# A change to a kernel

A Trainium2 kernel in raw Bass. Each change is traced through the code before it is run; then its result is given, and at the end why.

## The inputs

From the reference program:

~~~python
D_MODEL = 1024
BATCH = 1
SEQ = 256
DEPTH = 1
DEC_BATCH = 8
DEC_SEQ = 4
PAST_LEN = 2048
PAGE_SIZE = 128
D_MIX = D_MODEL
GLA_WIDTH = D_MIX // 2
GLA_HEADS = 4
GLA_DV = GLA_WIDTH // GLA_HEADS
GLA_KDIM = GLA_WIDTH // 2
GLA_DK = GLA_KDIM // GLA_HEADS
GLA_LOWRANK = 16
GLA_NORMALIZER = 16.0
HGRN_WIDTH = D_MIX - GLA_WIDTH
HGRN_EXPAND = 128
HGRN_HEADS = HGRN_WIDTH // HGRN_EXPAND
HGRN_DK = HGRN_EXPAND
HGRN_FDIM = HGRN_HEADS * HGRN_DK
HGRN_DV = HGRN_WIDTH // HGRN_HEADS
D_IN = 2 * GLA_KDIM + 2 * GLA_WIDTH + GLA_LOWRANK + 2 * HGRN_FDIM + 2 * HGRN_WIDTH
CHUNK = 64
N_EXPERTS = 32
TOP_K = 4
D_FF = D_MODEL
SWIGLU_LIMIT = 7.0
SWIGLU_ALPHA = 1.702
MOE_BLOCK = 128
PLE_DIM = 256
EPS = 1e-6
kernel_name = 'hymba_gla_hgrn2_moe_ple_step'
_drawn_inputs = setup_inputs
def setup_inputs(seed: int = 0) -> dict:
    key = jax.random.key(seed)
    ks = jax.random.split(key, 25)
    f32 = jnp.float32
    def nrm(k, shape, scale):
        return jax.random.normal(k, shape, f32) * scale
    return {
        'x_prompt': nrm(ks[0], (BATCH, SEQ, D_MODEL), 1.0),
        'x_sample': nrm(ks[1], (DEC_BATCH, DEC_SEQ, D_MODEL), 1.0),
        'p_prompt': nrm(ks[2], (DEPTH, BATCH, SEQ, PLE_DIM), 1.0),
        'p_sample': nrm(ks[3], (DEPTH, DEC_BATCH, DEC_SEQ, PLE_DIM), 1.0),
        'state_gla': nrm(ks[4], (DEPTH, DEC_BATCH, GLA_HEADS, GLA_DK, GLA_DV), 0.5),
        'state_hgrn': nrm(ks[5], (DEPTH, DEC_BATCH, HGRN_HEADS, HGRN_DK, HGRN_DV), 0.5),
        'g_mix': 1.0 + nrm(ks[6], (DEPTH, D_MODEL), 0.1),
        'w_in': nrm(ks[7], (DEPTH, D_MODEL, D_IN), D_MODEL ** -0.5),
        'w_gk2': nrm(ks[8], (DEPTH, GLA_LOWRANK, GLA_KDIM), GLA_LOWRANK ** -0.5),
        'b_gk2': nrm(ks[9], (DEPTH, GLA_KDIM), 0.1),
        'gn_gla': 1.0 + nrm(ks[10], (DEPTH, GLA_DV), 0.1),
        'lb_logits': nrm(ks[11], (DEPTH + 1, HGRN_FDIM), 0.1),
        'gn_hgrn': 1.0 + nrm(ks[12], (DEPTH, HGRN_DV), 0.1),
        'w_out': nrm(ks[13], (DEPTH, D_MIX, D_MODEL), D_MIX ** -0.5),
        'g_ffn': 1.0 + nrm(ks[14], (DEPTH, D_MODEL), 0.1),
        'w_router': nrm(ks[15], (DEPTH, D_MODEL, N_EXPERTS), D_MODEL ** -0.5),
        'b_router': nrm(ks[16], (DEPTH, N_EXPERTS), 0.01),
        'w_gu': nrm(ks[17], (DEPTH, N_EXPERTS, D_MODEL, 2 * D_FF), D_MODEL ** -0.5),
        'b_gu': nrm(ks[18], (DEPTH, N_EXPERTS, 2 * D_FF), 0.02),
        'w_dn': nrm(ks[19], (DEPTH, N_EXPERTS, D_FF, D_MODEL), D_FF ** -0.5),
        'b_dn': nrm(ks[20], (DEPTH, N_EXPERTS, D_MODEL), 0.02),
        'g_ple': 1.0 + nrm(ks[21], (DEPTH, D_MODEL), 0.1),
        'w_ple_gate': nrm(ks[22], (DEPTH, D_MODEL, D_MODEL), D_MODEL ** -0.5),
        'w_ple_proj': nrm(ks[23], (DEPTH, PLE_DIM, D_MODEL), PLE_DIM ** -0.5),
        'g_final': 1.0 + nrm(ks[24], (D_MODEL,), 0.1),
    }
def setup_inputs(seed=0):
    import zlib
    import numpy as np
    out = dict(_drawn_inputs(seed))
    spreads = {}
    factors = {'b_gu': 6.013, 'b_dn': 6.925, 'g_ple': 3.56}
    for name, (base, spread) in spreads.items():
        noise = np.random.default_rng([zlib.crc32(name.encode()), seed]).standard_normal(out[name].shape)
        drawn = base * np.exp(spread * noise) if base else spread * noise
        out[name] = __import__('jax').numpy.asarray(drawn.astype(out[name].dtype))
    for name, factor in factors.items():
        out[name] = (out[name] * factor).astype(out[name].dtype)
    return out
~~~

## The kernel

This version passes the check below. Parts that the changes do not touch are left out, as marked.

~~~python
from contextlib import ExitStack
import concourse.bass as bass
from concourse import mybir
F32 = mybir.dt.float32
I32 = mybir.dt.int32
U32 = mybir.dt.uint32
ALU = mybir.AluOpType
ACT = mybir.ActivationFunctionType
AX_X = mybir.AxisListType.X
P = 128
BANK = 512
EPS = 1e-6
SLOTS = 64
# ... lines 14 to 17 left out
class Links:
    def __init__(self, eng, sem, base=0):
        self.eng, self.sem, self.base, self.n = eng, sem, base, 0
    def add(self, ins):
        self.n += 1
        ins.then_inc(self.sem, 1)
    def wait(self):
        self.eng.wait_ge(self.sem, self.base + self.n)
def build(nc, io, out):
    D = io["x_prompt"].shape[2]
    L = io["x_prompt"].shape[1]
    SB, SL = io["x_sample"].shape[:2]
    S = SB * SL
    T = L + S
    E = io["w_router"].shape[2]
# ... lines 33 to 37 left out
    KD = D // P
    KF = FF // P
    TT = L // P
    NT = TT + 1
# ... lines 42 to 49 left out
    tiles = [(t * P, P) for t in range(TT)] + [(L, S)]
# ... lines 51 to 60 left out
    NG = len(group_cols)
    Z_Q1, Z_K1, Z_Q2, Z_F2, Z_V, Z_I2, Z_G1, Z_G2 = 0, 2, 4, 8, 12, 16, 20, 24
    NZ = NG * G
    WSLOTS = 4
    UNITS = KD + KF // 2
    UCOLS = 2 * FF
    assert 2 * FF == 2 * D
    with ExitStack() as ctx:
        def sb(name, shape, dt=F32):
            return ctx.enter_context(nc.sbuf_tensor(name, shape, dt))
        def sem(name):
            return ctx.enter_context(nc.semaphore(name))
        ring = sb("ring", [P, UNITS * UCOLS])
# ... lines 74 to 115 left out
        y2 = [blk[:, (4 + 2 * i) * bc:(6 + 2 * i) * bc] for i in range(2)]
        assert 8 * bc <= WSLOTS * KD * P and KF == KD and bc == BANK == D // 2 == FF // 2
        tok = sb("tok", [P, NT, D])
        hT = sb("hT", [P, KD, T])
        aT = sb("aT", [P, KD, T])
# ... lines 121 to 134 left out
        squares = tok[:].rearrange("p t d -> p (t d)")[:, 0:KD * T].rearrange("p (c t) -> p c t", t=T)
        pgt = blk[:, 0:2 * T].rearrange("p (i t) -> p i t", t=T)
        fin = blk[:, 2 * T:(2 + KD) * T].rearrange("p (c t) -> p c t", t=T)
# ... lines 138 to 141 left out
        rcol = sb("rcol", [P, NT])
        rinv = sb("rinv", [P, T])
        lnbuf = sb("lnbuf", [P, T])
        ident = sb("ident", [P, P])
        ones = sb("ones", [P, P])
# ... lines 147 to 154 left out
        eps = sb("eps", [P, 1])
# ... lines 156 to 189 left out
        ps = ctx.enter_context(nc.psum_tensor("ps", [P, 8, BANK], F32))
# ... lines 191 to 208 left out
        sq_ready = sem("sq_ready")
        ss_ready = sem("ss_ready")
        act_link = sem("act_link")
        rinv_ready = sem("rinv_ready")
# ... lines 213 to 218 left out
        w_loaded = [sem(f"w_loaded{i}") for i in range(WSLOTS)]
# ... lines 220 to 261 left out
        rc_done = sem("rc_done")
        rc_copied = sem("rc_copied")
# ... lines 264 to 266 left out
        xg_ready = sem("xg_ready")
        pg_scaled = sem("pg_scaled")
        h3_ready = sem("h3_ready")
        fin_ready = sem("fin_ready")
# ... lines 271 to 280 left out
        u_used = sem("u_used")
# ... lines 282 to 291 left out
        hid_ready = sem("hid_ready")
        hT_done = sem("hT_done")
        hT_copied = sem("hT_copied")
        yr_copied = sem("yr_copied")
        st_done = sem("st_done")
# ... lines 297 to 302 stand in the diff
        ov_xT_done = sem("ov_xT_done")
        ov_xT_copied = sem("ov_xT_copied")
        ov_gu_done = sem("ov_gu_done")
        ov_gate = sem("ov_gate")
        ov_chain = sem("ov_chain")
        ov_sig = sem("ov_sig")
        ov_hid = sem("ov_hid")
        ov_hT_done = sem("ov_hT_done")
        ov_hT_copied = sem("ov_hT_copied")
        ov_y_done = sem("ov_y_done")
        ov_y_copied = sem("ov_y_copied")
        ov_st_done = sem("ov_st_done")
# ... lines 315 to 321 stand in the diff
        out_stored = sem("out_stored")
        block = ctx.enter_context(nc.Block())
        LOOP_G = 5
# ... lines 325 to 331 stand in the diff
        PAIRS_E = E // 2
        CB_ALL = (PAIRS_E - 1) * (KD // 2)
        U_ALL = E * UNITS
        def unit_src(e, c):
# ... lines 336 to 339 left out
        def unit_dst(c):
            v = ring[:, c * UCOLS:(c + 1) * UCOLS]
# ... lines 342 to 345 left out
        def overflow_blocks(eng, most, body, after=None):
            n = eng.alloc_register(f"blocks_{eng.engine.name}")
            eng.reg_mov(n, 0)
            with eng.If(most > SLOTS):
# ... lines 350 to 358 left out
        def _(sp):
            cols = [(io["w_in"], c0 + j * P) for c0 in group_cols for j in range(G)]
            cols += [(io["w_out"], j * P) for j in range(KD)]
            def load_cols(i):
                w, c0 = cols[i]
                if i >= WSLOTS:
                    last = i - WSLOTS
                    if last < NZ:
                        sp.wait_ge(z_done, last + 1)
                    else:
                        sp.wait_ge(h_done, last - NZ + 1)
                sp.dma_start(wst[:, i % WSLOTS], w[0, :, c0:c0 + P].rearrange("(c p) n -> p c n", p=P)) \
                    .then_inc(w_loaded[i % WSLOTS], 16)
# ... lines 372 to 375 left out
            def load_state(u):
                sp.dma_start(states[u], state_dram(io["state_gla"], io["state_hgrn"], u)).then_inc(state_loaded[u], 16)
# ... lines 378 to 382 left out
            sp.wait_ge(att_done, HEADS)
# ... lines 384 to 387 left out
            sp.wait_ge(s_ready, 1)
            sp.dma_start(out[2][0, 0].rearrange("(u h) k v -> (h k) u v", h=2), s_hist[:, 0:PAIRS, NCH - 1, :]) \
                .then_inc(sp_stored, 16)
            sp.dma_start(out[3][0, 0].rearrange("h k v -> k h v"), s_hist[:, PAIRS:KU, NCH - 1, :]).then_inc(sp_stored, 16)
            for h in range(HEADS):
                if h in LATE_HEADS:
                    load_cols(NZ + LATE_HEADS.index(h))
                if h >= GH or h % 2 == 1:
                    u = h // 2 if h < GH else h - GH + PAIRS
                    sp.wait_ge(su_used, h + 1)
                    sp.dma_start(state_dram(out[4], out[5], u), states[u]).then_inc(s0_stored, 16)
            sp.wait_ge(su_done, HEADS)
            sp.dma_start(b_dn[0:E, :], io["b_dn"][0]).then_inc(bdn_loaded, 16)
            sp.wait_ge(o_ready, HEADS)
            sp.wait_ge(sp_stored, 16 * 2)
            sp.wait_ge(s0_stored, 16 * KU)
            for c in range(UNITS):
                if c < KD - WSLOTS:
                    load_cols(NZ + WSLOTS + c)
                sp.dma_start(unit_dst(c), unit_src(0, c)).then_inc(u_loaded[c], 16)
            for e in range(1, E):
                for c in range(UNITS):
                    sp.wait_ge(u_used, (e - 1) * UNITS + c + 1)
                    sp.dma_start(unit_dst(c), unit_src(e, c)).then_inc(u_loaded[c], 16)
            most = most_rows(sp)
            def load_block(n, e, j):
                sp.wait_ge(u_used, U_ALL)
                sp.wait_ge(ov_sel, n * 2 + 1)
                for c in range(UNITS):
                    sp.dma_start(unit_dst(c), unit_src(e, c)).then_inc(u_loaded[c], 16)
            def reload_last(n):
                sp.wait_ge(ov_added, n * KD)
                sp.dma_start(unit_dst(UNITS - 1), unit_src(E - 1, UNITS - 1)).then_inc(u_loaded[UNITS - 1], 16)
            overflow_blocks(sp, most, load_block, reload_last)
            for c in range(KD // 2):
# ... lines 423 to 435 stand in the diff
            lk.add(pool.memset(ident[:], 0.0))
            lk.add(pool.memset(ones[:], 1.0))
            lk.add(pool.memset(reset[:], 1.0))
            lk.add(pool.memset(maskf, 1.0))
            lk.add(pool.memset(seqmask[:], 1.0))
            lk.add(pool.memset(eps[:], EPS))
            lk.add(pool.memset(bgu[:], 0.0))
            lk.add(pool.iota(iota_i, pattern=[[1, BLOCKS * SLOTS]], base=1, channel_multiplier=0))
            lk.wait()
            pool.affine_select(out=ident[:], in_=ident[:], compare_op=ALU.not_equal, fill=1.0, base=0,
                               pattern=[[-1, P]], channel_multiplier=1).then_inc(consts_ready, 1)
            pool.dma_start(bgu[0:E, :], io["b_gu"][0]).then_inc(bgu_loaded, 16)
            pool.affine_select(out=upper[:], in_=ones[:], compare_op=ALU.is_gt, fill=0.0, base=0,
                               pattern=[[1, P]], channel_multiplier=-1).then_inc(consts_ready, 1)
            pool.memset(reset[:, 0:L].rearrange("p (n c) -> p n c", c=CHUNK)[:, :, 0:1], 0.0).then_inc(consts_ready, 1)
            pool.memset(reset[:, L:T].rearrange("p (n c) -> p n c", c=SL)[:, :, 0:1], 0.0).then_inc(consts_ready, 1)
            lk.add(pool.affine_select(out=maskf, in_=maskf, compare_op=ALU.is_ge, fill=0.0, base=0,
                                      pattern=[[1, P + 32]], channel_multiplier=-1))
            lk.wait()
# ... lines 455 to 457 left out
            lk.wait()
# ... lines 459 to 462 left out
            lk.wait()
# ... lines 464 to 466 left out
            for j in range(4):
                pool.dma_start(smask[j * S:(j + 1) * S, :], seqmask[:]).then_inc(smask_loaded, 16)
# ... lines 469 to 480 left out
            for h in range(HEADS):
# ... lines 482 to 485 left out
                pool.tensor_tensor(vmask[0:S, h % 2], tok[0:S, TT, h * P:(h + 1) * P].unsqueeze(1).to_broadcast([S, SB, P]),
                                   seqmask[0:S, :].unsqueeze(2).to_broadcast([S, SB, P]), ALU.mult).then_inc(vm_ready, 1)
            pool.wait_ge(ss_ready, 2)
            pool.memset(tok[32:64, TT, :], 0.0).then_inc(tok_zeroed, 1)
            pool.wait_ge(tok_zeroed, 1)
            pool.memset(tok[64:P, TT, :], 0.0).then_inc(tok_zeroed, 1)
        @block.scalar
        def _(act):
            lk = Links(act, act_link)
            act.dma_start(tok[:, 0:TT, :], io["x_prompt"][0].rearrange("(t p) d -> p t d", p=P)).then_inc(x_loaded, 16)
            act.dma_start(tok[0:S, TT, :], io["x_sample"].rearrange("b l d -> (b l) d")).then_inc(x_loaded, 16)
# ... lines 497 to 506 left out
            act.dma_start(b_rt[:], io["b_router"][0:1, :].to_broadcast([P, E])).then_inc(small_loaded, 16)
            act.dma_start(p_tok[:, 0:TT, :], io["p_prompt"][0, 0].rearrange("(t p) d -> p t d", p=P)).then_inc(ple_loaded, 16)
            act.dma_start(p_tok[0:S, TT, :], io["p_sample"][0].rearrange("b l d -> (b l) d")).then_inc(ple_loaded, 16)
            act.dma_start(w_pp[:], io["w_ple_proj"][0].rearrange("(c p) n -> p c n", p=P)).then_inc(ple_loaded, 16)
            for c in range(0, KD, 2):
# ... lines 512 to 517 stand in the diff
                lk.wait()
                act.activation(rinv[to], lnbuf[to], ACT.Exp, scale=-0.5).then_inc(rinv_ready, 1)
            act.wait_ge(xT_copied_v, KD // 2)
            act.wait_ge(xT_copied_a, KD // 2)
            act.activation(squares, hT[:], ACT.Square).then_inc(sq_ready, 1)
            act.wait_ge(consts_ready, 11)
            inv_rms(0)
            act.wait_ge(lb_ready, 1)
            act.activation(lbt[:, 1:3], lbt[:, 1:3], ACT.Exp).then_inc(lb_exp, 1)
            act.wait_ge(r1_done, 1)
            act.copy(r1T[:], ps[0:RANK, 7, 0:T]).then_inc(r1_copied, 1)
            act.wait_ge(gs_bias, 1)
            lk.add(act.activation(gs[:, 2], gs[:, 1], ACT.Exp, scale=-1.0))
            lk.wait()
            act.activation(gs[:, 2], gs[:, 2], ACT.Ln, bias=ones[:, 0:1], scale=1.0).then_inc(gs_exp, 1)
            def copy_groups(g0, g1):
                with act.Fori(g0, g1) as g:
                    for j in range(G):
                        act.wait_ge(z_done, g * G + (j + 1))
                        act.copy(z[:, bass.ds(g * G + j, 1), :], ps[:, j:j + 1, 0:T]).then_inc(z_copied, 1)
# ... lines 538 to 543 left out
            act.activation(lam[:, PAIRS:KU, :], lam[:, PAIRS:KU, :], ACT.Ln).then_inc(lnf_ready, 1)
            act.wait_ge(cum_ready, 1)
            act.activation(e_b, cum, ACT.Exp).then_inc(e_ready, 1)
            act.wait_ge(d1_ready, 1)
            act.activation(e_q, lam, ACT.Exp).then_inc(e_ready, 1)
            act.activation(e_k, lam, ACT.Exp, scale=-1.0).then_inc(e_ready, 1)
            copy_groups(3, 4)
            act.wait_ge(d3_ready, 1)
            act.activation(e_end, lam, ACT.Exp).then_inc(e_ready, 1)
# ... lines 553 to 555 left out
            def copy_late(i, bank):
                act.wait_ge(z_done, LATE + i + 1)
                act.copy(z[:, LATE + i, :], ps[:, bank, 0:T]).then_inc(z_copied, 1)
# ... lines 559 to 563 left out
            def heads_rinv(i):
# ... lines 565 to 567 left out
                lk.wait()
                act.activation(a, a, ACT.Exp, scale=-0.5).then_inc(orinv_ready, 1)
            for h in range(HEADS):
                act.wait_ge(o_done, h + 1)
                act.copy(o_raw[:, h, :], ps[:, 4, 0:T]).then_inc(o_copied, 1)
# ... lines 573 to 581 left out
            for c in range(KD):
                act.wait_ge(h_ready, c + 1)
                act.activation(squares[:, c, :], hT[:, c, :], ACT.Square).then_inc(sq_ready, 1)
            inv_rms(1)
            act.wait_ge(rc_done, 1)
            act.copy(rcol[:, 0:TT], ps[:, 1, 0:TT * P:P]).then_inc(rc_copied, 1)
            act.copy(rcol[0:S, TT:NT], ps[0:S, 1, TT * P:TT * P + 1]).then_inc(rc_copied, 1)
            act.wait_ge(rc_copied, 2)
            for t, (t0, n) in enumerate(tiles):
                act.wait_ge(xn_done, t + 1)
                act.activation(tok[0:n, t, :], ps[0:n, 2 + 2 * t:4 + 2 * t, :].rearrange("p b n -> p (b n)"), ACT.Copy,
                               scale=rcol[0:n, t:t + 1]).then_inc(xn_copied, 1)
            act.wait_ge(pk_ready, 1)
            act.activation(pk[:], pk[:], ACT.Exp).then_inc(pk_exp, 1)
            act.wait_ge(gateT_done, 1)
            act.copy(gateT[0:E, :], ps[0:E, 0, 0:T]).then_inc(gateT_copied, 1)
            def copy_gathered(g, j):
                act.wait_ge(xg_done, QUAD * g + j + 1)
                bank = XG_BANK[j] if g == 0 else 2
                act.copy(xsT[g % 2][:, 2 * j:2 * j + 2].rearrange("p c x s -> p (c x s)"), ps[:, bank, :]).then_inc(xs_copied, 1)
# ... lines 602 to 608 stand in the diff
            for e in range(E):
                if e:
                    copy_rows(e - 1)
                act.wait_ge(gate_ready, e + 1)
                act.activation(sbuf, gbuf, ACT.Sigmoid, scale=SWIGLU_ALPHA).then_inc(sigm_ready, 1)
                act.wait_ge(hT_done, e + 1)
                act.copy(hidT, ps[:, 3, :]).then_inc(hT_copied, 1)
                if e + QUAD < E:
                    copy_gathered(e // QUAD + 1, e % QUAD)
                if e % 2 == 1:
                    act.wait_ge(st_done, e // 2 + 1)
                    act.copy(selT[:], ps[:, 3, 0:T]).then_inc(st_copied, 1)
                if e < KD:
                    act.wait_ge(pp_done, e + 1)
                    act.copy(acc[:, e, :], ps[:, 4, 0:T]).then_inc(pp_copied, 1)
            copy_rows(E - 1)
            most = most_rows(act)
            def extra_block(n, e, j):
                act.wait_ge(ov_xs_done, n + 1)
                act.copy(xrow, ps[:, 2, :]).then_inc(ov_xs_copied, 1)
                act.wait_ge(ov_xT_done, n + 1)
                act.copy(xsel, ps[:, 3, :]).then_inc(ov_xT_copied, 1)
                act.wait_ge(ov_gate, n + 1)
                act.activation(sbuf, gbuf, ACT.Sigmoid, scale=SWIGLU_ALPHA).then_inc(ov_sig, 1)
                act.wait_ge(ov_hT_done, n + 1)
                act.copy(hidT, ps[:, 4, :]).then_inc(ov_hT_copied, 1)
                act.wait_ge(ov_st_done, n + 1)
                act.copy(selT1, ps[:, 4, 0:T]).then_inc(ov_st_copied, 1)
                act.wait_ge(ov_y_done, n + 1)
                act.copy(yrow, ps[:, 5, :]).then_inc(ov_y_copied, 1)
                act.wait_ge(ov_added, n * KD + KD)
            overflow_blocks(act, most, extra_block)
            for c in range(KD // 2):
# ... lines 642 to 647 stand in the diff
                if c:
                    act.wait_ge(h3_ready, c)
# ... lines 650 to 663 stand in the diff
                return pe.matmul(o, lhsT, rhs, start=start, stop=stop, skip_group_check=True)
            pe.wait_ge(consts_ready, 2)
            pe.wait_ge(x_loaded, 32)
            for c in range(KD):
                for t, (t0, n) in enumerate(tiles):
                    ins = pe.transpose(ps[:, c, t0:t0 + n], tok[0:n, t, c * P:(c + 1) * P], ident[0:n, 0:n])
# ... lines 670 to 672 left out
            pe.transpose(ps[:, 1, 0:NV], vec_rows[:], ident[0:NV, 0:NV]).then_inc(vec_done, 1)
            def project_chunk(j, a):
                for c in range(KD):
                    if a is acc and j == 0:
                        pe.wait_ge(xg0_ready, c + 1)
                    ins = mm(ps[:, j, 0:T], wst[:, j, c, :], a[:, c, :], c == 0, c == KD - 1)
# ... lines 679 to 681 left out
            for j in range(G):
                pe.wait_ge(w_loaded[j], 16)
                project_chunk(j, acc)
                if j == 0:
                    pe.wait_ge(sq_ready, 1)
                    for c in range(KD):
                        ins = mm(ps[:, SUM_BANK[0], 0:T], ones[:], squares[:, c, :], c == 0, c == KD - 1)
                    ins.then_inc(ss_ready, 1)
                if j == G - 2:
                    pe.wait_ge(r1w_loaded, 32)
                    pe.wait_ge(norm_ready, KD)
                    pe.wait_ge(rinv_ready, 1)
# ... lines 694 to 700 left out
            with pe.Fori(1, LOOP_G) as g:
                for j in range(G):
                    pe.wait_ge(w_loaded[j], 16 * (g + 1))
# ... lines 704 to 712 left out
            def project_late(i, bank):
                pe.wait_ge(w_loaded[i % G], 16 * (LOOP_G + i // G + 1))
# ... lines 715 to 774 left out
            def head_sums(h):
# ... lines 776 to 780 left out
                mm(ps[:, h % 4, 0:T], ones[:], osq[:, h, :], True, True).then_inc(oss_ready, 1)
# ... lines 782 to 851 left out
            def rinv_columns(bank):
                for t, (t0, n) in enumerate(tiles):
                    ins = pe.transpose(ps[0:n, bank, t * P:t * P + E], rinv[0:E, t0:t0 + n], ident[0:E, 0:E])
                ins.then_inc(rc_done, 1)
            rinv_columns(1)
            pe.wait_ge(memb_ready, 1)
            pe.wait_ge(rc_copied, 2)
# ... lines 859 to 898 left out
            def combine_half(p, half):
                pe.wait_ge(yr_copied, 4 * p + 4)
                pe.wait_ge(st_copied, p + 1)
                if 4 * p + 2 * half:
                    pe.wait_ge(rows_added, 4 * p + 2 * half)
                if half:
                    pe.wait_ge(yr_copied, 4 * p + 6)
# ... lines 906 to 909 left out
            def bias(e):
# ... lines 911 to 913 left out
            def gate_up(e, c):
# ... lines 915 to 921 left out
                ins.then_inc(u_used, 1)
            for c in range(4):
                gather_chunk(0, c)
            for e in range(E):
# ... lines 926 to 945 left out
                if e:
                    pe.wait_ge(yr_copied, 2 * e)
                if e >= 2:
                    pe.wait_ge(rows_added, 2 * (e - 2) + 1)
                for c in range(KF // 2):
                    pe.wait_ge(u_loaded[KD + c], 16 * e + 16)
                    for k in range(2):
                        kc = 2 * c + k
                        x0 = (kc % (KF // 2)) * P + (kc // (KF // 2)) * SLOTS
                        w0 = (KD + c) * UCOLS + k * D
                        ins = halves(5, hidT[:, x0:x0 + SLOTS], ring[:, w0:w0 + BANK], ring[:, w0 + BANK:w0 + D],
                                     kc == 0, kc == KF - 1)
                    ins.then_inc(u_used, 1)
                    if c == 1 and e % 2 == 1:
                        pe.wait_ge(selg_ready, g + 1)
                        for t, (t0, m) in enumerate(tiles):
                            ins = pe.transpose(ps[:, 3, t0:t0 + m], selg[0:m, t, j - 1:j + 1, :].rearrange("p a s -> p (a s)"),
                                               ident[0:m, 0:m])
                        ins.then_inc(st_done, 1)
                    if c == 2 and e < KD:
                        if e:
                            pe.wait_ge(pp_copied, e)
                        for k in range(PLE // P):
                            ins = mm(ps[:, 4, 0:T], w_pp[:, k, e * P:(e + 1) * P], pT[:, k, :], k == 0, k == PLE // P - 1)
                        ins.then_inc(pp_done, 1)
                if e < KD:
# ... lines 972 to 978 stand in the diff
                for t, (t0, m) in enumerate(tiles):
                    ins = halves(2, sel[0:m, t, 0, :], tok[0:m, t, 0:D // 2], tok[0:m, t, D // 2:D], t == 0, t == NT - 1)
                ins.then_inc(ov_xs_done, 1)
                for b in range(2):
                    halves(b, ehot[:], bgu[:, b * FF:b * FF + BANK], bgu[:, b * FF + BANK:(b + 1) * FF], True, False)
                pe.wait_ge(ov_xs_copied, n + 1)
                for c in range(KD // 2):
                    ins = pe.transpose(ps[:, 3, c * P:(c + 1) * P], xrow[:, c * P:(c + 1) * P], ident[:])
                ins.then_inc(ov_xT_done, 1)
                pe.wait_ge(ov_xT_copied, n + 1)
                for c in range(KD):
                    x0 = (c % (KD // 2)) * P + (c // (KD // 2)) * SLOTS
                    pe.wait_ge(u_loaded[c], n * 16 + (16 * E + 16))
                    for b in range(2):
                        w0 = c * UCOLS + b * FF
                        ins = halves(b, xsel[:, x0:x0 + SLOTS], ring[:, w0:w0 + BANK], ring[:, w0 + BANK:w0 + FF], False, c == KD - 1)
# ... lines 995 to 1004 left out
                for c in range(KF // 2):
                    pe.wait_ge(u_loaded[KD + c], n * 16 + (16 * E + 16))
                    for k in range(2):
                        kc = 2 * c + k
                        x0 = (kc % (KF // 2)) * P + (kc // (KF // 2)) * SLOTS
                        w0 = (KD + c) * UCOLS + k * D
                        ins = halves(5, hidT[:, x0:x0 + SLOTS], ring[:, w0:w0 + BANK], ring[:, w0 + BANK:w0 + D],
# ... lines 1012 to 1015 left out
                for c in range(KD):
                    if c:
                        pe.wait_ge(ov_added, n * KD + c)
                    r = slice((c // (KD // 2)) * SLOTS, (c // (KD // 2) + 1) * SLOTS)
                    x0 = (c % (KD // 2)) * P
# ... lines 1021 to 1070 stand in the diff
            for c in range(1, KD, 2):
                dve.wait_ge(xT_done, c + 1)
                dve.tensor_copy(hT[:, c, :], ps[:, c, 0:T]).then_inc(xT_copied_v, 1)
            dve.wait_ge(vec_done, 1)
            dve.tensor_copy(vecT[:], ps[:, 1, 0:NV]).then_inc(vec_copied, 1)
            dve.wait_ge(vec_copied, 1)
            for c in range(KD):
# ... lines 1078 to 1081 left out
                dve.tensor_scalar(acc[:, c, :], hT[:, c, :], vecT[:, V_MIX + c:V_MIX + c + 1], None, ALU.mult).then_inc(xg0_ready, 1)
            l0, l1 = vecT[:, V_LB:V_LB + HH], vecT[:, V_LB + HH:V_LB + 2 * HH]
            lk.add(dve.tensor_tensor(lbt[:, 0], l0, l1, ALU.max))
            lk.wait()
# ... lines 1086 to 1088 left out
            dve.wait_ge(rinv_ready, 1)
            for c in range(KD):
                dve.tensor_tensor(aT[:, c, :], acc[:, c, :], rinv[:], ALU.mult).then_inc(norm_ready, 1)
            for j in range(G):
                dve.wait_ge(z_done, j + 1)
                dve.tensor_tensor(z[:, j, :], ps[:, j, 0:T], rinv[:], ALU.mult).then_inc(z_copied, 1)
# ... lines 1095 to 1097 left out
            lk.wait()
            dve.scalar_tensor_tensor(gs[:, 1], gs[:, 0], -1.0, gs[:, 0], ALU.mult, ALU.max).then_inc(gs_bias, 1)
            dve.wait_ge(gs_exp, 1)
            lk.add(dve.scalar_tensor_tensor(gs[:, 0], gs[:, 0], 0.0, gs[:, 2], ALU.min, ALU.subtract))
            lk.wait()
# ... lines 1103 to 1105 left out
            lk.wait()
            lk.add(dve.reciprocal(lbt[:, 3], lbt[:, 3]))
            lk.wait()
            lk.add(dve.tensor_tensor(lbt[:, 4], lbt[:, 1], lbt[:, 3], ALU.mult))
            lk.wait()
            lk.add(dve.tensor_scalar(lbt[:, 5], lbt[:, 4], -1.0, 1.0, ALU.mult, ALU.add))
            lk.wait()
# ... lines 1113 to 1119 left out
            lk.wait()
            dve.tensor_scalar(f2, lam[:, PAIRS:KU, :], -1.0, 1.0, ALU.mult, ALU.add).then_inc(forget_ready, 1)
# ... lines 1122 to 1146 left out
            lk.wait()
# ... lines 1148 to 1157 left out
            for t, (t0, n) in enumerate(tiles):
# ... lines 1159 to 1167 left out
                if t == 0:
# ... lines 1169 to 1171 left out
                    dve.tensor_tensor(i2, i2, acc[:, 0:G, :], ALU.mult).then_inc(v_ready, 1)
            for t, (t0, n) in enumerate(tiles):
                dve.wait_ge(vt_done, t + 1)
                dve.tensor_copy(tok[0:n, t, :], ps[0:n, 2 * t:2 * t + 2, :].rearrange("p b n -> p (b n)")).then_inc(v_copied, 1)
            dve.wait_ge(consts_ready, 11)
            for h in range(HEADS):
# ... lines 1178 to 1180 left out
                dve.copy_predicated(att[0:S, h, L:T], maski[0:S, P:P + S], ps[0:S, h % 4, L:T]).then_inc(att_masked, 1)
# ... lines 1182 to 1209 left out
            def sample_state(h):
                u = h // 2 if h < GH else h - GH + PAIRS
                st = states[u]
                if h >= GH or h % 2 == 0:
                    lk.add(dve.tensor_tensor(st, st, dec[:, u, NCH:NCH + SB].unsqueeze(2).to_broadcast([P, SB, P]), ALU.mult))
                    lk.wait()
# ... lines 1216 to 1219 left out
            def head_norm(h):
# ... lines 1221 to 1223 left out
                lk.wait()
                dve.tensor_tensor(acc[:, h, :], o_raw[:, h, :], z[:, Z_G1 + h, :], ALU.mult).then_inc(o_ready, 1)
            for h in range(HEADS):
                sample_state(h)
                if h == GH - 1:
# ... lines 1229 to 1231 left out
                    lk.wait()
# ... lines 1233 to 1239 left out
            for c in range(KD):
# ... lines 1241 to 1243 left out
                dve.tensor_scalar(aT[:, c, :], hT[:, c, :], vecT[:, V_FFN + c:V_FFN + c + 1], None, ALU.mult).then_inc(xg_ready, 1)
            dve.wait_ge(lg_done, 1)
            dve.wait_ge(rinv_ready, 2)
            dve.tensor_tensor(lgs, ps[0:E, 1, 0:T], rinv[0:E, :], ALU.mult).then_inc(lgs_ready, 1)
# ... lines 1248 to 1251 left out
            lk.wait()
            for t, (t0, n) in enumerate(tiles):
                lk.add(dve.max(top8[0:n, t, :], logit[0:n, t, :]))
            lk.wait()
# ... lines 1256 to 1259 left out
            lk.wait()
            lk.add(dve.tensor_scalar(idxf[:], idx8[:, :, 0:TOPK], 1.0, None, ALU.add))
            lk.wait()
# ... lines 1263 to 1265 left out
            lk.wait()
# ... lines 1267 to 1269 left out
            lk.wait()
            lk.add(dve.reciprocal(psum_k[:, :, 1:2], psum_k[:, :, 0:1]))
            lk.wait()
            lk.add(dve.tensor_tensor(pk[:], pk[:], psum_k[:, :, 1:2].to_broadcast([P, NT, TOPK]), ALU.mult))
            lk.wait()
            lk.add(dve.tensor_tensor(gated.rearrange("p t k e -> p (t k) e"), onehot.rearrange("p t k e -> p (t k) e"),
                                     pk[:].rearrange("p t k -> p (t k)").unsqueeze(2).to_broadcast([P, NT * TOPK, E]), ALU.mult))
            lk.wait()
# ... lines 1278 to 1283 left out
            lk.wait()
            lk.add(dve.tensor_reduce(cnt_f[:, E:E + 1], cnt_f[:, 0:E], AX_X, ALU.max))
            lk.wait()
# ... lines 1287 to 1291 left out
            def hot(e):
                dve.tensor_copy(ehot[:], ident[:, e:e + 1].to_broadcast([P, SLOTS])).then_inc(ehot_ready, 1)
            def add_half(p, half):
                k = 4 * p + 2 * half
                if k:
                    dve.wait_ge(rows_added, k)
                dve.wait_ge(cb_done, k + 1)
                a = hT[:, 4 * half + 2:4 * half + 4, :]
                dve.tensor_tensor(a, a, ps[:, CB_BANK[2]:CB_BANK[2] + 2, 0:T], ALU.add).then_inc(rows_added, 1)
                dve.wait_ge(cb_done, k + 2)
                a = hT[:, 4 * half:4 * half + 2, :]
                dve.tensor_tensor(a, a, ps[:, CB_BANK[0]:CB_BANK[0] + 2, 0:T], ALU.add).then_inc(rows_added, 1)
            lk.wait()
# ... lines 1305 to 1307 left out
            for e in range(E):
                if e % QUAD == 0:
# ... lines 1310 to 1314 left out
                    dve.tensor_tensor(selg[:], sel[:], gate_e[:, :, e:e + QUAD].unsqueeze(3).to_broadcast([P, NT, QUAD, SLOTS]),
                                      ALU.mult).then_inc(selg_ready, 1)
# ... lines 1317 to 1320 left out
                dve.wait_ge(u_used, e * UNITS + KD)
# ... lines 1322 to 1325 left out
                dve.scalar_tensor_tensor(ubuf, ubuf, 1.0, gbuf, ALU.add, ALU.mult).then_inc(up_ready, 1)
                dve.wait_ge(up_ready, 2 * e + 2)
                dve.wait_ge(sigm_ready, e + 1)
                dve.tensor_tensor(ubuf, ubuf, sbuf, ALU.mult).then_inc(hid_ready, 1)
                if e + 1 < E:
# ... lines 1331 to 1336 stand in the diff
                dve.wait_ge(hid_ready, E)
                dve.wait_ge(rows_added, CB_ALL)
                dve.wait_ge(st_done, PAIRS_E)
                slot = iota1[:, bass.ds(j * SLOTS, SLOTS)]
                dve.tensor_tensor(sel[:, :, 0, :], slot.unsqueeze(1).to_broadcast([P, NT, SLOTS]),
                                  rankp[:, :, bass.ds(e, 1)].to_broadcast([P, NT, SLOTS]), ALU.is_equal).then_inc(ov_chain, 1)
                dve.wait_ge(ov_chain, n * 4 + 1)
                dve.tensor_copy(ehot[:], ident[:, bass.ds(e, 1)].to_broadcast([P, SLOTS])).then_inc(ov_sel, 1)
                for a, b, m in ((0, TT, P), (TT, NT, S)):
                    ins = dve.tensor_tensor(selg[0:m, a:b, 0:2, :], sel[0:m, a:b, 0, :].unsqueeze(2).to_broadcast([m, b - a, 2, SLOTS]),
                                            gate_e[0:m, a:b, bass.ds(e, 1)].unsqueeze(2).to_broadcast([m, b - a, 2, SLOTS]),
                                            ALU.mult)
# ... lines 1349 to 1353 left out
                dve.scalar_tensor_tensor(ubuf, ubuf, 1.0, gbuf, ALU.add, ALU.mult).then_inc(ov_chain, 1)
                dve.wait_ge(ov_chain, n * 4 + 3)
                dve.wait_ge(ov_sig, n + 1)
                dve.tensor_tensor(ubuf, ubuf, sbuf, ALU.mult).then_inc(ov_hid, 1)
# ... lines 1358 to 1365 left out
            for m in range(KD // 2):
                dve.wait_ge(cb_done, CB_ALL + m + 1)
                a = hT[:, 2 * m:2 * m + 2, :]
                b = LAST_BANK[m]
                dve.tensor_tensor(a, a, ps[:, b:b + 2, 0:T], ALU.add).then_inc(rows_added, 1)
                dve.wait_ge(rows_added, CB_ALL + m + 1)
# ... lines 1372 to 1377 stand in the diff
                lk.wait()
                dve.tensor_tensor(hT[:, c, :], hT[:, c, :], pgt[:, c % 2], ALU.add).then_inc(h3_ready, 1)
# ... lines 1380 to 1396 stand in the diff
def kernel(**inputs):
    import numpy as np
    import concourse.bacc as bacc
    from concourse.bass_utils import run_bass_kernel_spmd
    nc = bacc.Bacc("TRN2", target_bir_lowering=False, num_devices=1)
    arrays, io = {}, {}
    for name in _INS:
        a = np.ascontiguousarray(inputs[name])
        arrays[f"in_{name}"] = a
        io[name] = nc.dram_tensor(f"in_{name}", a.shape, mybir.dt.from_np(a.dtype), kind="ExternalInput").ap()
# ... lines 1407 to 1409 left out
    out = [nc.dram_tensor(f"out_{i}", tuple(s), F32, kind="ExternalOutput").ap() for i, s in enumerate(shapes)]
# ... lines 1411 to 1413 left out
~~~

## The check

Each version is built for the chip and then run in the instruction-level simulator with its race detector on. The run must end, and the outputs must be finite and agree with the reference within bounds. A version can fail by a data race, a semaphore race, a deadlock, NaN or inf, wrong values, a read of memory that it has not written, or a refusal by the build. The simulator fills memory that was never written with NaN and refuses most reads of bytes that still belong to an earlier tile.

## Change 1, to the kernel above

~~~diff
--- before.py
+++ after.py
@@ -297,6 +297,8 @@
         st_copied = sem("st_copied")
         cb_done = sem("cb_done")
         rows_added = sem("rows_added")
+        last_copied = sem("last_copied")
+        sq_summed = sem("sq_summed")
         ov_sel = sem("ov_sel")
         ov_xs_done = sem("ov_xs_done")
         ov_xs_copied = sem("ov_xs_copied")
@@ -315,7 +317,6 @@
         ov_st_copied = sem("ov_st_copied")
         ov_cb_done = sem("ov_cb_done")
         ov_added = sem("ov_added")
-        pg_loaded = sem("pg_loaded")
         pg_done = sem("pg_done")
         pg_sig = sem("pg_sig")
         out_copied = [sem(f"out_copied{t}") for t in range(NT)]
@@ -325,7 +326,8 @@
         LATE = LOOP_G * G
         LATE_HEADS = (0, 2, 3, 5)
         SQ_LAST = 1 + KD + KD // 2
-        SUM_BANK = (7, 0, 5, 5)
+        SUM_BANK = (7, 0, 7)
+        P_BANK = (0, 1, 5, 0, 1, 0, 1, 0)
         CB_BANK = (6, 7, 4, 5)
         LAST_BANK = (0, 6, 2, 4)
         XG_BANK = (2, 3, 6, 7)
@@ -423,13 +425,14 @@
                 sp.wait_ge(u_used, U_ALL - UNITS + c + 1)
                 sp.dma_start(ring[:, c * UCOLS:(c + 1) * UCOLS].rearrange("p (c n) -> p c n", c=2),
                              io["w_ple_gate"][0, 2 * c * P:(2 * c + 2) * P, :].rearrange("(c p) n -> p c n", p=P)) \
-                    .then_inc(pg_loaded, 16)
-            for t in range(TT):
-                sp.wait_ge(out_copied[t], 1)
-                sp.dma_start(out[0][0, t * P:(t + 1) * P, :], tok[:, t, :]).then_inc(out_stored, 16)
+                    .then_inc(w_loaded[c], 16)
+            for half in range(2):
+                sp.wait_ge(out_copied[1], half + 1)
+                sp.dma_start(out[0][0, P:2 * P, half * BANK:(half + 1) * BANK], tok[:, 1, half * BANK:(half + 1) * BANK]) \
+                    .then_inc(out_stored, 16)
             sp.wait_ge(out_copied[TT], 2)
             sp.dma_start(out[1].rearrange("b l d -> (b l) d"), tok[0:S, TT, :]).then_inc(out_stored, 16)
-            sp.wait_ge(out_stored, 16 * NT)
+            sp.wait_ge(out_stored, 16 * 5)
         @block.gpsimd
         def _(pool):
             lk = Links(pool, pool_link)
@@ -512,6 +515,7 @@
                 act.wait_ge(xT_done, c + 1)
                 act.copy(hT[:, c, :], ps[:, c, 0:T]).then_inc(xT_copied_a, 1)
             def inv_rms(k):
+                act.preload_act_table_set("natural_log_exp_and_others")
                 act.wait_ge(ss_ready, k + 1)
                 to, src = (slice(0, E), slice(E, 2 * E)) if k == 1 else (slice(0, P), slice(0, P))
                 lk.add(act.activation(lnbuf[to], ps[src, SUM_BANK[k], 0:T], ACT.Ln, bias=eps[src, 0:1], scale=1.0 / D))
@@ -602,7 +606,7 @@
             def copy_rows(e):
                 act.wait_ge(u_used, (e + 1) * UNITS)
                 to = y2[e // 2 % 2][(e % 2) * SLOTS:(e % 2 + 1) * SLOTS]
-                for half in range(2):
+                for half in range(2 if e < E - 1 else 1):
                     act.copy(to[:, half * BANK:(half + 1) * BANK], ps[half * SLOTS:(half + 1) * SLOTS, 5, :]).then_inc(yr_copied, 1)
             for j in range(QUAD):
                 copy_gathered(0, j)
@@ -642,6 +646,7 @@
                 act.wait_ge(rows_added, CB_ALL + c + 1)
                 act.activation(squares[:, 2 * c:2 * c + 2, :], hT[:, 2 * c:2 * c + 2, :], ACT.Square).then_inc(sq_ready, 1)
             inv_rms(2)
+            act.preload_act_table_set("sigmoid_and_others")
             for c in range(KD):
                 act.wait_ge(pg_scaled, c + 1)
                 act.activation(pgt[:, c % 2], pgt[:, c % 2], ACT.Sigmoid).then_inc(pg_sig, 1)
@@ -650,14 +655,23 @@
                     act.activation(squares[:, c - 1, :], hT[:, c - 1, :], ACT.Square).then_inc(sq_ready, 1)
             act.wait_ge(h3_ready, KD)
             act.activation(squares[:, KD - 1, :], hT[:, KD - 1, :], ACT.Square).then_inc(sq_ready, 1)
-            inv_rms(3)
+            act.preload_act_table_set("natural_log_exp_and_others")
+            act.wait_ge(ss_ready, 4)
+            lk.add(act.activation(rcol[:, 0:TT], ps[:, 5, 0:TT], ACT.Ln, bias=eps[:, 0:1], scale=1.0 / D))
+            lk.add(act.activation(rcol[0:S, TT:NT], ps[0:S, 5, TT:NT], ACT.Ln, bias=eps[0:S, 0:1], scale=1.0 / D))
+            lk.wait()
+            act.activation(rcol[:, 0:TT], rcol[:, 0:TT], ACT.Exp, scale=-0.5).then_inc(rinv_ready, 1)
+            act.activation(rcol[0:S, TT:NT], rcol[0:S, TT:NT], ACT.Exp, scale=-0.5).then_inc(rinv_ready, 1)
+            act.wait_ge(rinv_ready, 5)
             act.wait_ge(rc_done, 2)
-            act.copy(rcol[:, 0:TT], ps[:, 1, 0:TT * P:P]).then_inc(rc_copied, 1)
-            act.copy(rcol[0:S, TT:NT], ps[0:S, 1, TT * P:TT * P + 1]).then_inc(rc_copied, 1)
-            act.wait_ge(rc_copied, 4)
-            act.activation(tok[:, 0, :], ps[:, 6:8, :].rearrange("p b n -> p (b n)"), ACT.Copy, scale=rcol[:, 0:1]) \
-                .then_inc(out_copied[0], 1)
+            for half in range(2):
+                act.activation(tok[:, 0, half * BANK:(half + 1) * BANK], ps[:, 6 + half, :], ACT.Copy, scale=rcol[:, 0:1]) \
+                    .then_inc(out_copied[0], 1)
             act.activation(tok[0:S, TT, 0:BANK], ps[0:S, 4, :], ACT.Copy, scale=rcol[0:S, TT:NT]).then_inc(out_copied[TT], 1)
+            for half in range(2):
+                act.wait_ge(out_copied[0], half + 1)
+                act.dma_start(out[0][0, 0:P, half * BANK:(half + 1) * BANK], tok[:, 0, half * BANK:(half + 1) * BANK]) \
+                    .then_inc(out_stored, 16)
         @block.tensor
         def _(pe):
             def mm(o, lhsT, rhs, start, stop):
@@ -972,7 +986,8 @@
                     pe.wait_ge(pp_copied, e + 1)
             most = most_rows(pe)
             def extra_block(n, e, j):
-                pe.wait_ge(yr_copied, 2 * E)
+                pe.wait_ge(yr_copied, 2 * E - 1)
+                pe.wait_ge(last_copied, 1)
                 pe.wait_ge(st_copied, PAIRS_E)
                 pe.wait_ge(rows_added, CB_ALL)
                 pe.wait_ge(ov_sel, n * 2 + 1)
@@ -1021,50 +1036,52 @@
                     mm(ps[:, 6, 0:T], yrow[r, x0:x0 + P], selT1[r, :], True, True).then_inc(ov_cb_done, 1)
                 pe.wait_ge(ov_added, n * KD + KD)
             overflow_blocks(pe, most, extra_block)
-            pe.wait_ge(yr_copied, 2 * E)
+            pe.wait_ge(yr_copied, 2 * E - 1)
             pe.wait_ge(st_copied, PAIRS_E)
             pe.wait_ge(rows_added, CB_ALL)
             for c in range(KD):
+                if c == KD // 2:
+                    pe.wait_ge(last_copied, 1)
                 ins = combine(PAIRS_E - 1, c, LAST_BANK[c // 2] + c % 2)
                 if c % 2:
                     ins.then_inc(cb_done, 1)
             def final_chunk(c):
-                if c == 0:
-                    pe.wait_ge(rinv_ready, 3)
-                pe.wait_ge(sq_ready, SQ_LAST + c + 1)
-                ins = mm(ps[:, SUM_BANK[3], 0:T], ones[:], squares[:, c, :], c == 0, c == KD - 1)
-                if c == KD - 1:
-                    ins.then_inc(ss_ready, 1)
                 pe.wait_ge(fin_ready, c + 1)
                 for t, (t0, n) in enumerate(tiles):
                     if t < TT or c < KD // 2:
                         b = (6, 2, 4)[t] + c // 4
                         pe.transpose(ps[0:n, b, (c % 4) * P:(c % 4 + 1) * P], fin[:, c, t0:t0 + n], ident[:])
-            pe.wait_ge(pg_loaded, 16 * (KD // 2))
-            pe.wait_ge(rows_added, CB_ALL + 1)
+            def final_sums(c, start, stop):
+                for t, (t0, n) in enumerate(tiles):
+                    ins = mm(ps[0:n, 5, t:t + 1], squares[:, c, t0:t0 + n], ones[:, 0:1], start and t == 0, stop)
+                return ins
             for c in range(KD):
                 if c >= 2:
-                    pe.wait_ge(pg_scaled, c - 1)
-                for i in range(KD):
-                    k = i
+                    pe.wait_ge(pg_scaled, (0, 0, 0, 1, 2, 4, 5, 6)[c])
+                for k in range(KD):
                     if c == 0:
-                        pe.wait_ge(xg_ready, KD + i + 1)
-                    ins = mm(ps[:, c % 2, 0:T], ring[:, k * D + c * P:k * D + (c + 1) * P], aT[:, k, :], i == 0, i == KD - 1)
+                        if k % 2 == 0:
+                            pe.wait_ge(w_loaded[k // 2], 16 * (NG + 3))
+                        pe.wait_ge(xg_ready, KD + k + 1)
+                    ins = mm(ps[:, P_BANK[c], 0:T], ring[:, k * D + c * P:k * D + (c + 1) * P], aT[:, k, :], k == 0, k == KD - 1)
                 ins.then_inc(pg_done, 1)
-                if c == 0:
-                    pe.wait_ge(sq_ready, SQ_LAST)
-                    for k in range(KD):
-                        ins = mm(ps[:, SUM_BANK[2], 0:T], ones[:], squares[:, k, :], k == 0, k == KD - 1)
-                    ins.then_inc(ss_ready, 1)
+                if c == 1:
+                    pe.wait_ge(sq_summed, 1)
+                    mm(ps[:, SUM_BANK[2], 0:T], ones[:], squares[:, 0, :], True, True).then_inc(ss_ready, 1)
                 if c >= 2:
+                    if c == 2:
+                        pe.wait_ge(rinv_ready, 3)
                     final_chunk(c - 2)
-            for c in range(KD - 2, KD):
-                final_chunk(c)
+            final_chunk(KD - 2)
             pe.wait_ge(pg_scaled, KD)
+            pe.wait_ge(sq_summed, KD - 1)
+            final_sums(0, True, False)
+            pe.wait_ge(sq_ready, SQ_LAST + KD)
+            final_sums(KD - 1, False, True).then_inc(ss_ready, 1)
+            final_chunk(KD - 1)
             for c in range(KD // 2, KD):
-                pe.transpose(ps[0:S, 0, (c % 4) * P:(c % 4 + 1) * P], fin[:, c, L:T], ident[:])
-            pe.wait_ge(rinv_ready, 4)
-            rinv_columns(1)
+                ins = pe.transpose(ps[0:S, 1, (c % 4) * P:(c % 4 + 1) * P], fin[:, c, L:T], ident[:])
+            ins.then_inc(rc_done, 1)
         @block.vector
         def _(dve):
             lk = Links(dve, chain)
@@ -1331,6 +1348,8 @@
                     hot(e + 1)
                 if e >= 2:
                     add_half(e // 2 - 1, e % 2)
+            dve.wait_ge(u_used, U_ALL)
+            dve.tensor_copy(y2[(PAIRS_E - 1) % 2][SLOTS:P, BANK:D], ps[SLOTS:P, 5, :]).then_inc(last_copied, 1)
             most = most_rows(dve)
             def extra_block(n, e, j):
                 dve.wait_ge(selg_ready, E // QUAD)
@@ -1372,6 +1391,14 @@
                 for k in (2 * m, 2 * m + 1):
                     dve.tensor_scalar(aT[:, k, :], hT[:, k, :], vecT[:, V_PLE + k:V_PLE + k + 1], None, ALU.mult) \
                         .then_inc(xg_ready, 1)
+            n_sq = 1 + KD
+            for a, b in ((0, 2), (4, 6)):
+                dve.wait_ge(sq_ready, n_sq + b // 2 + 1)
+                lk.add(dve.tensor_tensor(squares[:, a:a + 2, :], squares[:, a:a + 2, :], squares[:, b:b + 2, :], ALU.add))
+            lk.wait()
+            lk.add(dve.tensor_tensor(squares[:, 0:2, :], squares[:, 0:2, :], squares[:, 4:6, :], ALU.add))
+            lk.wait()
+            dve.tensor_tensor(squares[:, 0, :], squares[:, 0, :], squares[:, 1, :], ALU.add).then_inc(sq_summed, 1)
             def finish(c):
                 dve.wait_ge(pg_sig, c + 1)
                 lk.add(dve.tensor_tensor(pgt[:, c % 2], pgt[:, c % 2], acc[:, c, :], ALU.mult))
@@ -1380,17 +1407,27 @@
                 dve.wait_ge(h3_ready, c + 1)
                 dve.tensor_scalar(fin[:, c, :], hT[:, c, :], vecT[:, V_FIN + c:V_FIN + c + 1], None, ALU.mult) \
                     .then_inc(fin_ready, 1)
+            def add_square(c):
+                dve.wait_ge(sq_ready, SQ_LAST + c + 1)
+                if c > 1:
+                    dve.wait_ge(sq_summed, c)
+                dve.tensor_tensor(squares[:, 0, :], squares[:, 0, :], squares[:, c, :], ALU.add).then_inc(sq_summed, 1)
             dve.wait_ge(rinv_ready, 3)
             for c in range(KD):
                 dve.wait_ge(pg_done, c + 1)
-                dve.tensor_tensor(pgt[:, c % 2], ps[:, c % 2, 0:T], rinv[:], ALU.mult).then_inc(pg_scaled, 1)
+                dve.tensor_tensor(pgt[:, c % 2], ps[:, P_BANK[c], 0:T], rinv[:], ALU.mult).then_inc(pg_scaled, 1)
                 if c:
                     finish(c - 1)
+                if c > 2:
+                    add_square(c - 2)
             finish(KD - 1)
-            dve.wait_ge(rc_copied, 4)
-            dve.tensor_scalar(tok[:, 1, :], ps[:, 2:4, :].rearrange("p b n -> p (b n)"), rcol[:, 1:2], None, ALU.mult) \
-                .then_inc(out_copied[1], 1)
-            dve.tensor_scalar(tok[0:S, TT, BANK:D], ps[0:S, 0, :], rcol[0:S, TT:NT], None, ALU.mult).then_inc(out_copied[TT], 1)
+            add_square(KD - 2)
+            dve.wait_ge(rinv_ready, 5)
+            dve.wait_ge(rc_done, 2)
+            for half in range(2):
+                dve.tensor_scalar(tok[:, 1, half * BANK:(half + 1) * BANK], ps[:, 2 + half, :], rcol[:, 1:2], None, ALU.mult) \
+                    .then_inc(out_copied[1], 1)
+            dve.tensor_scalar(tok[0:S, TT, BANK:D], ps[0:S, 1, :], rcol[0:S, TT:NT], None, ALU.mult).then_inc(out_copied[TT], 1)
 _INS = ["x_prompt", "x_sample", "p_prompt", "p_sample", "state_gla", "state_hgrn", "g_mix", "w_in", "w_gk2", "b_gk2",
         "gn_gla", "lb_logits", "gn_hgrn", "w_out", "g_ffn", "w_router", "b_router", "w_gu", "b_gu", "w_dn", "b_dn",
         "g_ple", "w_ple_gate", "w_ple_proj", "g_final"]
~~~

### Trace

1. Hunks in order.
 - Semaphores: `last_copied` and `sq_summed` are added, `pg_loaded` is removed.
 - Constants: `SUM_BANK` becomes (7, 0, 7); `P_BANK` = (0,1,5,0,1,0,1,0) is new.
 - SP: the gate weights signal `w_loaded[c]`. The tile 1 output is stored in halves, and the last wait is `16 * 5`.
 - ACT: table preloads; one half dropped from `copy_rows(E-1)`; final Ln/Exp straight into `rcol` from bank 5; outputs in halves with their own DMAs.
 - PE: waits use `2 * E - 1` and `last_copied`; new banks; `final_sums`; sample chunks 4..7 go to bank 1; `rc_done` moves.
 - DVE: the last y2 half, the tree sum of squares, `add_square`, new final waits.

2. Gate loads. Z_G2=24 with four chunks gives NZ=28, G=4, NG=7. `cols` has 28+8=36 entries over four slots, so nine loads each, 144. `.then_inc(w_loaded[c], 16)` for c=0..3 makes 160. PE waits `16 * (NG + 3)` = 160 on `w_loaded[k // 2]`, k even 0..6, indices 0..3. Ring block c holds k=2c and 2c+1, because UCOLS=2D. The SP load waits `u_used`, which PE raises after its unit work, so these loads follow all column loads. The value agrees.

3. Last row copy. For e=31, ACT does only half 0: `to[:, 0:512]` from `ps[0:64,5]`. Total `yr_copied` is 31*2+1=63=2E-1. Does the DVE copy fill exactly the missing part? (PAIRS_E-1)%2 = 1, rows 64:128, columns 512:1024, source `ps[64:128,5,:]`: yes, after `u_used >= U_ALL`. ACT and DVE may read bank 5 together, but in quadrants 0-1 and 2-3. The Trainium skill's PSUM page says different quadrants of a bank may be accessed at once. The other `yr_copied` waits reach at most 2*31=62 and 4*14+6=62.

4. Use of that half. `combine` is left out. The y2 copies lay chunks out by column, so chunks 0..3 are in columns 0:512 and 4..7 in 512:1024. PE waits 63 first, and `last_copied` at c=4. Bank 5 is written only at c=7 (LAST_BANK[3]+1), after both readers. `extra_block` waits for both copies before anything. DVE reaches its copy after `add_half(14, 1)`, whose `cb_done` values PE raises without needing `last_copied`; no cycle.

5. Removed PE wait `rows_added, CB_ALL + 1`. Could chunk 0 overwrite bank 0 before DVE reads it? `xg_ready >= KD+1` is waited at k=0, and DVE raises it only after `wait_ge(rows_added, CB_ALL + m + 1)` with m=0. That covers banks 0 and 1. By k=7 the value 16 implies m=3, so banks 2..7 are free too.

6. Projection banks. c=2 goes to bank 5, free by step 5, with a wait of 0. c=3, bank 0: prior user chunk 0, wait 1. c=4, bank 1: chunk 1, wait 2. c=5, bank 0: chunk 3, wait 4. c=6, bank 1: chunk 4, wait 5. c=7, bank 0: chunk 5, wait 6. Every wait equals the previous user's index plus one. DVE reads `P_BANK[c]`, the same table.

7. Sum for the third norm. `n_sq` = 9. Pair (0,2) waits 11, covering squares 0:4; pair (4,6) waits 13, covering all. Then `lk.wait()`, a two-chunk add, `lk.wait()`, and the final add raises `sq_summed` to 1. All eight chunks are in. PE multiplies by ones into bank 7 and raises ss_ready 3; ACT reads `SUM_BANK[2]`=7. Bank 7's old contents were read at m=1, earlier on DVE. The first transposes into bank 7 come with chunk 4, after `rinv_ready >= 3`.
 ACT overwrites `squares[:, 0]` only after `inv_rms(2)`, hence after PE's read and DVE's tree.

8. Deadlock trial. PE c=0 and c=1 need no `pg_scaled`. DVE then gets rinv_ready 3 and scales chunks 0 and 1. PE c=2 runs, and `final_chunk(0)` needs `fin_ready` 1 from `finish(0)` in DVE trip 1. DVE trip 3 needs `pg_done` 4; PE c=3 needs only pg_scaled 1 plus `final_chunk(0)`. `add_square(1)` in DVE trip 3 needs sq_ready 15: ACT trip 2 gives it after pg_scaled 3 and h3_ready 2, both earlier. At DVE trip 7, `add_square(5)` needs sq_ready 19, from ACT trip 6. After the loop, `add_square(6)` needs 20, from ACT trip 7 with h3_ready 7. No cycle.

9. Running sum. `add_square(1)` makes `sq_summed` 2; c=2 waits 2 and makes 3; c=6 waits 6 and makes 7. PE waits KD-1=7. `squares[:, 7]` is added by PE after `sq_ready` 21 = 13+8, the exact total. Chunk 0's write by ACT (value 14) precedes value 15 on the same engine, so `add_square(1)` reads it complete.

10. `final_sums` in bank 5. Chunk 2's result there was read by pg_scaled 3; PE has waited 8. t=0 starts with 128 partitions and clears the bank's bits in all four quadrants. Columns 1 and 2 then overwrite, because their bits are clear. The second call has start False everywhere and adds. Outputs are [n,1] from lhsT [128,n] and `ones[:, 0:1]`: token sums on partitions. Only the t=0 matmul of the first call starts and the columns are disjoint, so none loses its partial sum.

11. Final scale. ACT waits ss_ready 4, does Ln into `rcol`, `lk.wait()`, then Exp raises `rinv_ready` 3 to 5. Rows above S of column TT are not read. Bank 5 is not written after ss_ready 4: `final_chunk(7)` uses 7 and 3, the sample transposes bank 1. Chunk 6 left bank 1 by pg_scaled 7. `rc_done` is 1 from `rinv_columns(1)` and 2 here; TensorE completes matmuls in order, so 2 covers banks 2, 3, 4, 6 and 7. All remaining `rc_copied` waits are for 2.

12. Output overlays. `squares` covers tok columns 0..2303. Writes to tok follow rinv_ready 5 or program order after it, hence ss_ready 4, hence PE's last reads and `sq_summed` 7. ACT reads banks 6, 7, 4; DVE reads 2, 3, 1; no bank is shared. The tok halves are disjoint. Each DMA waits for its own half. out_stored: 2 from ACT, 2+1 from SP, 80 in all, waited as the full total.

13. y2[1] is blk 3072..4095; fin is 576..2879 and pgt below it. No overlap with the new DVE write.

14. Table preloads. Both set names appear in the Trainium skill's "ScalarE: Activation LUTs". Ln and Exp share the first, Sigmoid has the second, and the page names square as a cheap function and says cheap functions fill every set. Whether the builder accepts `preload_act_table_set` cannot be read from the printed lines. The semaphore count grows by one net.

15. Weighing. No fault is found. The riskiest new access is PE's use of bank 5 and the accumulated `squares[:, 0]` in `final_sums`; it is closed by `pe.wait_ge(pg_scaled, KD)` and `pe.wait_ge(sq_summed, KD - 1)`. Residual risk lies in the unseen `combine` and the preload call. The forecast is a pass.

Verdict before the run: it passes the check (chance of passing: 85 in 100).

### Result

The version passed the check. It also gave the right result on a Trainium2 chip.

## Why change 1 passed

A near version failed with a data race:

~~~text
PsumBankConflict: PSUM bank conflict (core 0): Activation READ(ps) and the earlier PE WRITE(ps) both use PSUM bank 7, partitions 0-31, and nothing orders them: the earlier instruction is PE instruction #2855 and engine Activation is only synchronized with PE instructions through #2854.
Prior Instruction I-5722 :  PE Matmult wait:S[fin_ready]>=8 out=[dt.float32@ps_set+3968:[[4096, 128], [1, 128]]] in=[dt.float32@ident_set:[[128, 128], [1, 128]], dt.float32@wst_set+2592:[[4096, 128], [1, 128]]] start_tensor_calc=True stop_tensor_calc=True is_transpose=True tile_size=(128, 128) tile_position=(0, 0) 
[cut]
~~~

From that version to this one:

~~~diff
--- before.py
+++ after.py
@@ -664,4 +664,5 @@
             act.activation(rcol[0:S, TT:NT], rcol[0:S, TT:NT], ACT.Exp, scale=-0.5).then_inc(rinv_ready, 1)
             act.wait_ge(rinv_ready, 5)
+            act.wait_ge(rc_done, 2)
             for half in range(2):
                 act.activation(tok[:, 0, half * BANK:(half + 1) * BANK], ps[:, 6 + half, :], ACT.Copy, scale=rcol[:, 0:1]) \
~~~

ACT's final read of bank 7 could most easily have broken; banks 6 and 4 get their last transposes before `ss_ready` 4. ACT waits `ss_ready` 4 before its Ln, but PE raises that count in `final_sums(KD - 1, False, True)`. Only afterwards does PE run `final_chunk(KD - 1)`, whose transposes write chunk 7 into banks 7 and 3, and then the sample transposes into bank 1. So `ss_ready` 4 and the self-raised `rinv_ready` 5 say nothing about those writes. What orders them is `act.wait_ge(rc_done, 2)`: PE raises `rc_done` to 2 on its last sample transpose, and the Trainium skill's TensorE page says matmuls start and complete in program order, so every earlier transpose is done.

The near version lacked exactly that ACT wait. Its message names an ACT read of bank 7 against the PE transpose gated by `fin_ready` >= 8, with ACT synchronised only through #2854 and the transpose being #2855. The output offset 3968 is 7*512 + 3*128, which is chunk 7, tile 0. The rule, from the PSUM skill page and the message, is that accesses by two engines to one bank and quadrant must be ordered by a semaphore. DVE carries its own `dve.wait_ge(rc_done, 2)` before reading banks 2, 3 and 1.

The trace in hindsight. The forecast was right. Step 11 decided it: `rc_done` 2 covers banks 2, 3, 4, 6 and 7, and the near run confirms what that wait guards. Step 15 names another place, bank 5 and `final_sums`, as the riskiest. Step 14 is false in "the page names square as a cheap function": the page's filler list is relu, copy, identity, abs, and square stands only in the general list of functions and in the 1 ULP budget row. Step 4 rested on the left-out `combine`, and step 14 left the acceptance of `preload_act_table_set` open; the pass settles both for the build and the simulator, and the right result on the chip supports them there.

To carry over. When a completion count is raised before an engine's last writes to PSUM, as with `ss_ready` ahead of `final_chunk(KD - 1)`, check that each reader of those banks is also ordered after the last write, for example by a wait on a count raised by that write itself or by a later matmul or transpose of that engine.
